# A change to a kernel

A Trainium2 kernel in raw Bass for eight cores. Each change is traced through the code before it is run; then its result is given, and at the end why.

## The inputs

From the reference program:

~~~python
D_MODEL = 1024
BATCH = 8
SEQ = 4096
DEPTH = 2
DEC_BATCH = 4
DEC_SEQ = 4096
PAST_LEN = 128
CHUNK = 128
A_HEADS = 4
A_HEAD_DIM = 128
A_WIDTH = A_HEADS * A_HEAD_DIM
B_WINDOWS = (2, 4, 8, 16)
B_GROUPS = len(B_WINDOWS)
B_GROUP_DIM = 128
B_WIDTH = B_GROUPS * B_GROUP_DIM
AB_IN = 2 * A_WIDTH + B_WIDTH
AB_OUT = A_WIDTH + B_WIDTH
C_WIDTH = D_MODEL
CONV_W = 3
D_FF = -(-8 * D_MODEL // (3 * 256)) * 256
N_AB_LAYERS = (DEPTH + 1) // 2
N_C_LAYERS = DEPTH // 2
EPS = 1e-6
kernel_name = "hybrid_gmlp_pool_shortconv_encoder"
def setup_inputs(seed: int = 0) -> dict:
    key = jax.random.key(seed)
    ks = jax.random.split(key, 17)
    f32 = jnp.float32
    nrm = lambda k, shape, scale: jax.random.normal(k, shape, f32) * scale
    return {
        "x_prompt": jax.random.normal(ks[0], (BATCH, SEQ, D_MODEL), f32),
        "x_sample": jax.random.normal(ks[1], (DEC_BATCH, DEC_SEQ, D_MODEL), f32),
        "norm_g": 1.0 + nrm(ks[2], (DEPTH, 4, D_MODEL), 0.02),
        "ab_w_in": nrm(ks[3], (N_AB_LAYERS, D_MODEL, AB_IN), D_MODEL ** -0.5),
        "ab_v_norm_g": 1.0 + nrm(ks[4], (N_AB_LAYERS, A_WIDTH), 0.02),
        "ab_w_spatial": nrm(ks[5], (N_AB_LAYERS, A_HEADS, CHUNK, CHUNK), CHUNK ** -0.5),
        "ab_b_spatial": 1.0 + nrm(ks[6], (N_AB_LAYERS, A_HEADS, CHUNK), 0.02),
        "ab_w_pool": nrm(ks[7], (N_AB_LAYERS, B_GROUPS, B_GROUP_DIM, B_GROUP_DIM), B_GROUP_DIM ** -0.5),
        "ab_pool_scale": 1.0 + nrm(ks[8], (N_AB_LAYERS, B_WIDTH), 0.02),
        "ab_w_out": nrm(ks[9], (N_AB_LAYERS, AB_OUT, D_MODEL), AB_OUT ** -0.5),
        "c_w_in": nrm(ks[10], (N_C_LAYERS, D_MODEL, 3 * C_WIDTH), D_MODEL ** -0.5),
        "c_conv_w": nrm(ks[11], (N_C_LAYERS, CONV_W, C_WIDTH), CONV_W ** -0.5),
        "c_w_out": nrm(ks[12], (N_C_LAYERS, C_WIDTH, D_MODEL), C_WIDTH ** -0.5),
        "ffn_w_gate": nrm(ks[13], (DEPTH, D_MODEL, D_FF), D_MODEL ** -0.5),
        "ffn_w_up": nrm(ks[14], (DEPTH, D_MODEL, D_FF), D_MODEL ** -0.5),
        "ffn_w_down": nrm(ks[15], (DEPTH, D_FF, D_MODEL), D_FF ** -0.5),
    }
~~~

## The kernel

This version passes the check below. Parts that the changes do not touch are left out, as marked.

~~~python
import contextlib
import numpy as np
import concourse.bass as bass
import concourse.mybir as mybir
from concourse.bass_utils import run_bass_kernel_spmd
F32 = mybir.dt.float32
BF16 = mybir.dt.bfloat16
AF = mybir.ActivationFunctionType
ALU = mybir.AluOpType
D = 1024
SEQ = 4096
DFF = 2816
NFF = 22
EPS = 1e-6
N_CORES = 8
FULL_TILES = [512] * 8
PART_TILES = [384, 512, 384, 384, 384]
TILE_T = FULL_TILES + PART_TILES
NT = len(TILE_T)
HALO_TILE = 8
SEG_FIRST = (0, 8)
SEG_LAST = (7, 12)
def tile_width(t):
    return TILE_T[t] + (160 if t == HALO_TILE else 16)
ZC0, UC0, VC0, O0, FF0, DN0, CC0, O1, FF1, DN1 = 0, 2, 4, 6, 10, 32, 40, 48, 52, 74
NSLAB = 82
SLAB_COLS = [2048] * 10 + [2048] * 22 + [2816] * 8 + [3072] * 8 + [2048] * 4 + [2048] * 22 + [2816] * 8
SLAB_OFF = [0]
# ... lines 29 to 34 stand in the diff
    k = w.shape[0]
    sub = w[:, cols].reshape(k // 128, 128, len(cols))
    return np.ascontiguousarray(sub.transpose(1, 0, 2)).reshape(128, -1)
# ... lines 38 to 41 left out
    for lo in (1024, 1280):
        parts.append(_pack_k(w_in, ar(lo, lo + 256)))
    for lo in (0, 256):
# ... lines 45 to 70 left out
C_CW = 68
# ... lines 72 to 113 left out
class Sig:
    def __init__(self, step=1):
        self.sem, self.step, self.count, self.value = None, step, 0, {}
    def tick(self, *key):
        self.count += self.step
        self.value[key] = self.count
        return self.step
    def at(self, *key):
        return self.value.get(key, 1)
    def has(self, *key):
        return key in self.value
class Count:
    def then_inc(self, sem, by):
        return self
    def wait_ge(self, sem, value):
        return self
# ... lines 130 to 133 left out
def advance(steps, k):
    for _ in range(k):
        if next(steps, "end") == "end":
            return
def finish_steps(steps):
    for _ in steps:
        pass
SIG_NAMES = ("group", "evac", "rstd", "square", "vn", "tap0", "fold", "xg", "sqsum", "scaled", "resid", "pooled",
             "stats", "shift", "mixed", "gated", "ffh", "cvprod", "conv1", "conv2", "convd", "edge", "cast", "setup",
# ... lines 143 to 149 stand in the diff
N1_SUMS = {(0, 0): 11, (0, 1): 13, (1, 0): 16, (1, 1): 18}
N1_PAIRS = [8, 9, 10, 11, 13, 14, 15, 16]
CHAIN_AT, PRE_SUMS, PRE_ROOT, XN_AT, XG_AT = 8, (15, 19), 19, 19, 21
# ... lines 153 to 178 left out
def build_nc():
    nc = bass.Bass("TRN2", target_bir_lowering=False)
    xin = [nc.dram_tensor(f"xin{t}", [128, 8 * tile_width(t)], F32, kind="ExternalInput").ap() for t in range(NT)]
# ... lines 182 to 185 left out
    ice_d = nc.dram_tensor("ice", [128, NT * 64], F32, kind="ExternalInput").ap()
    wbf = nc.dram_tensor("wbf", [SLAB_OFF[-1]], BF16).ap()
    width = lambda t: TILE_T[t] + int(t == HALO_TILE)
    x1d = [nc.dram_tensor(f"x1d{t}", [128, 8, width(t)], F32).ap() for t in range(NT)]
    x3d = [nc.dram_tensor(f"x3d{t}", [128, 8, TILE_T[t]], F32).ap() for t in range(NT)]
    g3d = [nc.dram_tensor(f"g3d{t}", [128, 8, TILE_T[t]], BF16).ap() for t in range(NT)]
    h0d = [nc.dram_tensor(f"h0d{t}", [128, NFF, width(t)], BF16).ap() for t in range(NT)]
    es = contextlib.ExitStack()
    def sb(name, shape, dt):
        return es.enter_context(nc.sbuf_tensor(name, shape, dt))
    with es:
        XW = 544
        XA = [sb(f"XA{s}", [128, 8, XW], F32) for s in range(2)]
        X2 = sb("X2", [128, 8, 512], F32)
        X = [XA[0], XA[1], X2]
# ... lines 201 to 212 stand in the diff
        TT = [sb(f"TT{r}", [128, 512], F32) for r in range(2)]
        CST = sb("CST", [128, NCST], F32)
        WSPB = sb("WSPB", [128, NWSP], BF16)
        ICE = [sb(f"ICE{i}", [128, 64], F32) for i in range(2)]
        ONES = sb("ONES", [128, 128], BF16)
        RS1 = sb("RS1", [128, XW], F32)
# ... lines 219 to 221 left out
        SQP = sb("SQP", [128, 8, 512], BF16)
# ... lines 223 to 227 left out
        EC = [sb(f"EC{s}", [128, 8, 6], F32) for s in range(2)]
        PL = [sb(f"PL{s}", [128, 8], F32) for s in range(2)]
        TMP = sb("TMP", [128, 5, 8], F32)
# ... lines 231 to 235 left out
        (group, evac, rstd, square, vn, tap0, fold, xg_ready, sqsum, scaled, resid, pooled, stats, shift, mixed, gated,
         ffh, cvprod, conv1, conv2, convd, edge, cast, setup, pedge, ends, pconst, ppart, pleft,
         halocol) = (S[name] for name in SIG_NAMES)
        dma_sem = lambda name: es.enter_context(nc.semaphore(name))
        cst_in, wsp_in = dma_sem("cst_in"), dma_sem("wsp_in")
        ice_in = [dma_sem(f"ice{i}") for i in range(2)]
        x_in = [[dma_sem(f"xi{a}{c}") for c in range(8)] for a in range(2)]
# ... lines 243 to 251 stand in the diff
        ring_in = [dma_sem(f"rg{i}") for i in range(NRS)]
        stage_in = [dma_sem(f"st{i}") for i in range(4)]
        wb_out = [dma_sem(f"wb{i}") for i in range(4)]
        cast_dma = [dma_sem(f"cv{g}") for g in range(len(CAST_GROUPS))]
        Hc = [ARENA[:, k * 256:(k + 1) * 256].bitcast(BF16) for k in range(NFF)]
        Zt = ARENA[:, 0:2304].rearrange("p (g w) -> p g w", g=4)
# ... lines 258 to 265 left out
        HPART = (0, 6, 12, 17, NFF)
# ... lines 267 to 271 left out
        CW = lambda k, c: CST[:, C_CW + k * 8 + c: C_CW + k * 8 + c + 1]
        CW8 = lambda k: CST[:, C_CW + k * 8: C_CW + k * 8 + 8]
        BSR = lambda h, n: CST[:, C_BS + 128 * h:C_BS + 128 * h + 128].unsqueeze(1).broadcast_to([128, n, 128])
        MASK = [CST[:, C_MASK + k:C_MASK + k + 1] for k in range(2)]
        nchunk = lambda t: TILE_T[t] // 128 + int(t == HALO_TILE)
        zparts = lambda t: [(0, TILE_T[t] + (32 if t == HALO_TILE else 16))] if TILE_T[t] < 500 else [(0, 264), (264, 528)]
# ... lines 278 to 297 stand in the diff
        n_first = [k for k in range(len(USES)) if first[k]]
        store_no = {USES[k][0]: i for i, k in enumerate(n_first)}
        stage_of, stage_uses = {}, [0] * 4
        rot = 0
        for k in n_first:
            cols = SLAB_COLS[USES[k][0]]
# ... lines 304 to 310 left out
        last_staged = (n_first[-1], 1)
# ... lines 312 to 327 left out
        def tensor_program(pe):
# ... lines 329 to 361 left out
            def post_sum(k, t, q):
                sums(SQ, q, oute(k, t), POST, post_freed[0], ("post", k, t))
                if q == 1:
                    post_freed[0] = ("post", k, t)
# ... lines 366 to 369 left out
            def zvu(n):
# ... lines 371 to 383 left out
                T = TILE_T[n]
# ... lines 385 to 422 left out
                                pe.wait_ge(xg_ready.sem, xg_ready.at("pre", 1, c, kc))
# ... lines 424 to 427 left out
            def mix(n):
                T = TILE_T[n]
# ... lines 430 to 442 left out
            def out_group(k, t, i, s3, col, nk, rhs):
                b = bank(("o", k, t, i), evac, "id", k, t, i)
                Te = oute(k, t)
                for kc in range(nk):
                    if i == 0:
                        if k == 0:
                            if kc < 4:
                                pe.wait_ge(pooled.sem, pooled.at(t, kc))
                                if pedge.has(t, kc):
                                    pe.wait_ge(pedge.sem, pedge.at(t, kc))
                            else:
                                pe.wait_ge(gated.sem, gated.at(t, kc - 4))
# ... lines 455 to 463 stand in the diff
                        else:
                            pe.wait_ge(ffh.sem, ffh.at(1, t, kc))
                    ins = pe.matmul(PS[:, b, 0:Te], s3[:, kc, col:col + 128], rhs(kc), start=kc == 0, stop=kc == nk - 1)
                ins.then_inc(group.sem, group.tick("o", k, t, i))
            def out(k, t):
                Te = oute(k, t)
                for i in range(8):
                    if k in (0, 2):
                        if i % 2 == 0:
                            s3 = slab_ready((O0 if k == 0 else O1) + i // 2, t).rearrange("p (k c) -> p k c", k=8)
                        if k == 0:
                            out_group(k, t, i, s3, i % 2 * 128, 8,
                                      lambda kc: Rt[:, kc, 0:Te] if kc < 4 else AB[kc - 4][:, 0:Te])
                        else:
                            out_group(k, t, i, s3, i % 2 * 128, 8, lambda kc: CB[t % 2][:, kc, 0:Te])
# ... lines 479 to 485 stand in the diff
                Te = width(t) if l == 0 else TILE_T[t]
                xg = XG[1 + t % 2] if l == 0 else XG[2 - 2 * (t % 2)]
                for f in range(NFF):
# ... lines 489 to 497 stand in the diff
                                            start=kc == 0, stop=kc == 7)
                        ins.then_inc(group.sem, group.tick("gp"[u], l, t, f))
# ... lines 500 to 513 left out
            def fold_pool():
                for s in range(4):
                    k = use_of[O0 + s, 0]
                    s3 = place[k].rearrange("p (k c) -> p k c", k=8)
                    pe.wait_ge(cast.sem, cast.at(k, 1))
# ... lines 519 to 561 left out
            for i, _ in enumerate(out(2, LAST)):
                if i == 0:
                    post_sum(2, LAST - 1, 1)
                if i == 7:
                    pre_sum(2, LAST - 1, 0)
                    pre_sum(2, LAST - 1, 1)
# ... lines 568 to 573 stand in the diff
                finish_steps(out(3, n))
            post_sum(3, LAST, 1)
        def scalar_program(act):
# ... lines 577 to 584 left out
            def root(out, src, n, key):
                act.activation(out=out, in_=src, func=AF.Ln, scale=1.0, bias=EPS).then_inc(rstd.sem, rstd.tick("ln", *key))
                act.wait_ge(rstd.sem, rstd.at("ln", *key))
                act.activation(out=out, in_=out, func=AF.Exp, scale=-0.5, bias=0.0).then_inc(rstd.sem, rstd.tick(*key))
            def n1(t):
                HW = tile_width(t) // 2
                for h in range(2):
                    sl = slice(h * HW, h * HW + HW)
                    for c in range(8):
                        if h == 0:
                            act.wait_ge(x_in[t % 2][c], 16 * (t // 2 + 1))
                        s = sq_slot(SQ, c, ("n1", t, h))
                        act.activation(out=s[:, 0:HW], in_=XA[t % 2][:, c, sl], func=AF.Square, scale=1.0, bias=0.0).then_inc(
# ... lines 598 to 604 left out
            def zvu(n):
                T = TILE_T[n]
# ... lines 607 to 614 left out
                for j in range(4):
# ... lines 616 to 619 left out
                    last = n != HALO_TILE and j % 2 == 1
# ... lines 621 to 672 left out
                        act.wait_ge(ends.sem, ends.at("ec", c, k - 2))
                    elif c > 0:
                        act.wait_ge(ends.sem, ends.at("ec", c - 1, 7))
# ... lines 676 to 717 left out
                        square.sem, square.tick("pre", k, t, c))
# ... lines 719 to 723 left out
                    act.wait_ge(xg_ready.sem, xg_ready.at("pre", *r2_last[0], 7))
# ... lines 725 to 739 left out
                            act.wait_ge(ends.sem, ends.at("ec", LAST, 7))
# ... lines 741 to 785 left out
            def conv_and_out(n):
                key = (1, n) if n < NT else (2, LAST - 2)
                ci = cin(n - 1, range(8))
# ... lines 789 to 841 left out
        def vector_program(dve):
# ... lines 843 to 854 left out
            def xn_out(t):
                W = tile_width(t)
# ... lines 857 to 870 left out
            def pool(n):
                T = TILE_T[n]
# ... lines 873 to 892 left out
                for g in range(4):
                    src = Pt if g % 2 == 0 else Qt
# ... lines 895 to 926 left out
            def mix(n):
                T = TILE_T[n]
                nj = T // 128
                for h in range(4):
# ... lines 931 to 940 left out
                    if n == HALO_TILE:
                        dve.scalar_tensor_tensor(out=fb[:, T:T + 1], in0=PS[:, b, T:T + 1], scalar=gv,
                                                 in1=CST[:, C_BSH + h:C_BSH + h + 1], op0=ALU.mult, op1=ALU.add).then_inc(
# ... lines 944 to 946 left out
                    if h == 0:
                        dve.wait_ge(pooled.sem, pooled.at(n, 3))
                        if pedge.has(n, 3):
                            dve.wait_ge(pedge.sem, pedge.at(n, 3))
                    dve.tensor_tensor(out=AB[h][:, 0:Te], in0=fb[:, 0:Te], in1=H[:, h, 0:Te], op=ALU.mult).then_inc(
                        gated.sem, gated.tick(n, h))
                    yield
            def scale(k, t, c):
# ... lines 955 to 958 left out
                dve.tensor_tensor(out=H[:, c, 0:Te], in0=H[:, c, 0:Te], in1=R1[:, 0:Te], op=ALU.mult).then_inc(
                    scaled.sem, scaled.tick(k, t, c))
            def add(k, t, c):
                Te = oute(k, t)
                dve.wait_ge(scaled.sem, scaled.at(k, t, c))
                if k == 0 and t == HALO_TILE and c == 0:
                    dve.tensor_copy(out=XA[t % 2][:, :, 8 + Te - 1:8 + Te], in_=XA[t % 2][:, :, Te + 23:Te + 24]).then_inc(
                        halocol.sem, halocol.tick(t))
# ... lines 967 to 974 stand in the diff
                pre = quads(SQP, ("pre", k, t), oute(k, t)) if k < 3 else iter(())
                for c in range(9):
# ... lines 977 to 986 left out
            def xg_out(k, t):
                Te = oute(k, t)
                xg = XG[1 + t % 2] if k == 0 else XG[0] if k == 1 else XG[1]
                for c in range(8):
                    if c == 0:
                        dve.wait_ge(rstd.sem, rstd.at("pre", k, t))
                        if k == 0 and t >= 2:
                            dve.wait_ge(group.sem, group.at("p", 0, t - 2, NFF - 1))
                        elif k == 1:
                            dve.wait_ge(group.sem, group.at("c", t - 1, 7, 0) if t else group.at("vlast", LAST))
                        elif k == 2 and t == 0:
                            dve.wait_ge(group.sem, group.at("p", 0, LAST, NFF - 1))
# ... lines 999 to 1002 left out
                                                 xg_ready.sem, xg_ready.tick("pre", k, t, c))
# ... lines 1004 to 1023 left out
            def cin(c, chunks):
                T, Te = TILE_T[c], width(c)
                last = chunks[-1]
                for k in [*chunks, last + 1]:
                    if k <= last:
# ... lines 1029 to 1033 left out
                            dve.wait_ge(ends.sem, ends.at("ec", c, k - 2))
                        elif c > 0:
                            dve.wait_ge(ends.sem, ends.at("ec", c - 1, 7))
                        dve.tensor_tensor(out=TT[r][:, 0:Te], in0=PS[:, bank_of.get(("c", c, k, 2), 2), 0:Te],
                                          in1=GC[:, 0:Te], op=ALU.mult).then_inc(cvprod.sem, cvprod.tick(c, k))
                        yield
                    if k > chunks[0]:
# ... lines 1041 to 1043 left out
                        dve.scalar_tensor_tensor(out=CV[r][:, 1:T - 1], in0=TT[r][:, 1:T - 1], scalar=CW(1, d),
                                                 in1=CV[r][:, 1:T - 1], op0=ALU.mult, op1=ALU.add).then_inc(
# ... lines 1046 to 1048 left out
                        dve.scalar_tensor_tensor(out=CV[r][:, 1:T - 1], in0=TT[r][:, 2:T], scalar=CW(2, d),
                                                 in1=CV[r][:, 1:T - 1], op0=ALU.mult, op1=ALU.add).then_inc(
# ... lines 1051 to 1054 left out
                        if d == 0:
                            if c >= 2:
                                dve.wait_ge(group.sem, group.at("o", 2, c - 2, 7))
                            elif c == 0:
                                dve.wait_ge(group.sem, group.at("o", 0, LAST, 7))
                            else:
                                for h in range(4):
                                    dve.wait_ge(h_out[h], 16 * h_stores(h, LAST))
# ... lines 1063 to 1081 stand in the diff
                    k = n_first[cast_done[0]]
                    if before[k] is not None:
                        dve.wait_ge(group.sem, group.at(*USES[before[k]][1]))
                        if first[before[k]]:
                            m = store_no[USES[before[k]][0]]
                            dve.wait_ge(wb_out[m % 4], 16 * (m // 4 + 1))
                    npc = stage_of[k, 0][3]
                    for i in range(npc):
                        h, m, w, _ = stage_of[k, i]
                        dve.wait_ge(stage_in[h], 16 * m)
                        dve.tensor_copy(out=place[k][:, i * w:i * w + w], in_=STG[h][:, 0:w]).then_inc(
                            cast.sem, cast.tick(k, i))
# ... lines 1094 to 1100 left out
            for n in range(NT + 1):
                fs = ffn(0, n - 1) if n > 0 else iter(range(NFF))
                if n < NT:
# ... lines 1104 to 1113 left out
                    pre, xg = quads(SQP, ("pre", 0, n), width(n)), xg_out(0, n)
# ... lines 1115 to 1117 left out
                for f, _ in enumerate(fs, OUT_AT):
# ... lines 1119 to 1127 left out
                    if f in (XN_AT, XN_AT + 1):
                        advance(xn, 4)
                    if n < NT and f == XG_AT:
                        finish_steps(xg)
            def conv_and_out(n):
                key = (1, n) if n < NT else (2, LAST - 2)
# ... lines 1134 to 1147 stand in the diff
                finish_steps(xg_out(*key))
            for n in range(NT):
                post = quads(SQ, ("post", 1, n), width(n))
# ... lines 1151 to 1176 left out
        def pool_program(pool):
            cast_next = [NDIRECT]
            def cast_dram(last):
                while cast_next[0] < last:
                    j = cast_next[0]
                    g = [i for i, (lo, hi) in enumerate(CAST_GROUPS) if lo <= j < hi][0]
                    lo, hi = SLAB_OFF[j], SLAB_OFF[j + 1]
                    pool.dma_start(out=wbf[lo:hi].rearrange("(p c) -> p c", p=128),
                                   in_=wsrc[lo:hi].rearrange("(p c) -> p c", p=128)).then_inc(cast_dma[g], 16)
                    cast_next[0] += 1
            def pool_edges(n):
                T = TILE_T[n]
                ic = ICE[n % 2]
                first_one = True
                for g in range(4):
                    src = Pt if g % 2 == 0 else Qt
                    for ed in range(2):
                        if n not in (SEG_FIRST if ed == 0 else SEG_LAST):
                            continue
                        if first_one:
                            pool.wait_ge(ice_in[n % 2], 16 * (n // 2 + 1))
# ... lines 1198 to 1201 left out
                        pool.tensor_tensor(out=EDG[:, k * 8:k * 8 + 8], in0=src[:, g, 8 + c0:16 + c0],
                                           in1=ic[:, g * 16 + ed * 8:g * 16 + ed * 8 + 8], op=ALU.mult).then_inc(
                                               ppart.sem, ppart.tick("edg", n, k))
                        pool.wait_ge(ppart.sem, ppart.at("edg", n, k))
                        pool.tensor_tensor(out=Rt[:, g, c0:c0 + 8], in0=EDG[:, k * 8:k * 8 + 8],
                                           in1=Zt[:, g, 8 + c0:16 + c0], op=ALU.subtract).then_inc(
                                               pedge.sem, pedge.tick(n, g))
            def end_columns(c, chunks):
                T = TILE_T[c]
                s = c % 2
                for k in chunks:
# ... lines 1213 to 1219 stand in the diff
                    if c == HALO_TILE:
                        pool.tensor_copy(out=HAL[:, k:k + 1], in_=TT[r][:, T:T + 1])
                    pool.wait_ge(evac.sem, evac.at("cB", c, k))
                    pool.tensor_copy(out=EC[s][:, k, 4:6], in_=GB[r][:, 0:T:T - 1]).then_inc(
                        ends.sem, ends.tick("ec", c, k))
            def edges(t):
                T = TILE_T[t]
                s = t % 2
                e = lambda k: EC[s][:, :, k]
                tm = lambda k: TMP[:, k, :]
                pool.wait_ge(ends.sem, ends.at("ec", t, 7))
                pool.tensor_tensor(out=tm(1), in0=e(0), in1=CW8(1), op=ALU.mult).then_inc(ppart.sem, ppart.tick(1, t))
                pool.tensor_tensor(out=tm(2), in0=e(1), in1=CW8(2), op=ALU.mult).then_inc(ppart.sem, ppart.tick(2, t))
                pool.wait_ge(ppart.sem, ppart.at(2, t))
                pool.tensor_tensor(out=tm(1), in0=tm(1), in1=tm(2), op=ALU.add).then_inc(ppart.sem, ppart.tick(3, t))
                pool.wait_ge(ppart.sem, ppart.at(3, t))
                if t not in SEG_FIRST or t == HALO_TILE:
                    if t == HALO_TILE:
                        pool.tensor_scalar(out=tm(3), in0=HAL[:, :], scalar1=MASK[0], scalar2=None, op0=ALU.mult).then_inc(
                            ppart.sem, ppart.tick(4, t))
                        pool.wait_ge(ppart.sem, ppart.at(4, t))
                        pool.tensor_tensor(out=tm(3), in0=tm(3), in1=CW8(0), op=ALU.mult).then_inc(
                            ppart.sem, ppart.tick(5, t))
                    else:
                        pool.tensor_tensor(out=tm(3), in0=EC[1 - s][:, :, 3], in1=CW8(0), op=ALU.mult).then_inc(
# ... lines 1245 to 1276 left out
                        ends.sem, ends.tick("last", t))
                else:
                    pool.tensor_copy(out=tm(4), in_=tm(1)).then_inc(ends.sem, ends.tick("last", t))
            pool.memset(ONES[:, :], 1.0 / D).then_inc(pconst.sem, pconst.tick("ones"))
            pool.wait_ge(cst_in, 16)
            def store_h(t, p):
                q = 11 * t + p
                pool.wait_ge(ffh.sem, ffh.at(0, t, 2 * p + 1))
                pool.dma_start(out=h0d[t][:, 2 * p:2 * p + 2, :], in_=HS[:, 2 * q % 8:2 * q % 8 + 2, 0:width(t)]).then_inc(
                    h_out[q % 4], 16)
            def store_x(k, t, h):
                pool.wait_ge(resid.sem, resid.at(k, t, 4 * h + 3))
                c = slice(4 * h, 4 * h + 4)
                if k == 0:
                    pool.dma_start(out=x1d[t][:, c, :], in_=XA[t % 2][:, c, 8:8 + width(t)]).then_inc(x1_out[t % 2][h], 16)
                elif k == 2:
                    pool.dma_start(out=x3d[t][:, c, :], in_=X[t % 3][:, c, 0:TILE_T[t]]).then_inc(x3_out[t % 3][h], 16)
                else:
                    pool.dma_start(out=yout[t].rearrange("p (c w) -> p c w", c=8)[:, c, :],
                                   in_=X[1 + t % 2][:, c, 0:TILE_T[t]]).then_inc(y_out[t % 2][h], 16)
            def store_g3(t, h):
                pool.wait_ge(xg_ready.sem, xg_ready.at("pre", 2, t, 4 * h + 3))
                c = slice(4 * h, 4 * h + 4)
                pool.dma_start(out=g3d[t][:, c, :], in_=XG[1][:, c, 0:TILE_T[t]]).then_inc(g3_out[h], 16)
            for n in range(NT + 1):
                if n < NT:
                    pool_edges(n)
# ... lines 1304 to 1311 stand in the diff
                if n < NT and n >= 3:
                    for h in range(2):
                        store_x(2, n - 3, h)
                    for h in range(2):
                        store_g3(n - 3, h)
# ... lines 1317 to 1322 stand in the diff
                    for h in range(2):
                        store_g3(n - 3, h)
# ... lines 1325 to 1331 left out
        load_no, loads_on = {}, [0] * NRS
        for k in range(len(USES)):
            if not first[k]:
                loads_on[k % NRS] += 1
# ... lines 1336 to 1394 stand in the diff
                    h, _, w, _ = stage_of[k, i]
                    if stage_prev[k, i] is not None:
                        sp.wait_ge(cast.sem, cast.at(*stage_prev[k, i]))
                    sp.dma_start(out=STG[h][:, 0:w], in_=flat(wsrc, j)[:, i * w:i * w + w]).then_inc(stage_in[h], 16)
            def store_slab(k):
                j = USES[k][0]
                m = store_no[j]
                if O0 <= j < FF0:
                    sp.wait_ge(fold.sem, fold.at(k, 1))
                sp.wait_ge(cast.sem, cast.at(k, stage_of[k, 0][3] - 1))
                if m >= 4:
                    sp.wait_ge(wb_out[m % 4], 16 * (m // 4))
# ... lines 1407 to 1412 stand in the diff
                        m = store_no[USES[before[k]][0]]
                        sp.wait_ge(wb_out[m % 4], 16 * (m // 4 + 1))
                if j < NDIRECT:
                    m = store_no[j]
                    sp.wait_ge(wb_out[m % 4], 16 * (m // 4 + 1))
                else:
                    g = [i for i, (lo, hi) in enumerate(CAST_GROUPS) if lo <= j < hi][0]
# ... lines 1420 to 1426 stand in the diff
                if first[k]:
                    stage(k)
                    waiting.append(k)
                    if len(waiting) > 2:
                        store_slab(waiting.pop(0))
                else:
                    while waiting:
                        store_slab(waiting.pop(0))
# ... lines 1435 to 1459 stand in the diff
        programs = (tensor_program, scalar_program, vector_program, pool_program, sync_program)
        for _ in range(2):
# ... lines 1462 to 1473 left out
def prepare_core_inputs(core, xall, inp, wsrc):
# ... lines 1475 to 1477 left out
    for t in range(NT):
        sq, off, T = tiles[t]
        W = tile_width(t)
# ... lines 1481 to 1491 left out
        for g in range(4):
            h = 2 ** g
            for ed in range(2):
                pos = off + (np.arange(8) if ed == 0 else T - 8 + np.arange(8))
# ... lines 1496 to 1515 left out
~~~

## The check

Each version is built for the chip and then run in the instruction-level simulator with its race detector on. The run must end, and the outputs must be finite and agree with the reference within bounds. A version can fail by a data race, a semaphore race, a deadlock, NaN or inf, wrong values, a read of memory that it has not written, or a refusal by the build. The simulator fills memory that was never written with NaN and refuses most reads of bytes that still belong to an earlier tile.

## Change 1, to the kernel above

~~~diff
--- before.py
+++ after.py
@@ -29,6 +29,7 @@
 for _u in SLAB_COLS:
     SLAB_OFF.append(SLAB_OFF[-1] + 128 * _u)
 CAST_GROUPS = [(32, 36), (36, 40), (40, 44), (44, 48), (48, 52), (52, 58), (58, 66), (66, 74), (74, 82)]
+CAST_A = 52
 NDIRECT = 32
 STAGE_COLS = 1024
 def _pack_k(w, cols):
@@ -143,7 +144,7 @@
              "pedge", "ends", "pconst", "ppart", "pleft", "halocol")
 OUT_GPOST = (1, 3, 5, 7)
 OUT_GPRE = (2, 4, 6, None)
-NRS = 12
+NRS = 16
 LAST = NT - 1
 MIX_AT, OUT_AT = 5, 7
 N1_SLOT = [8, 8, 9, 9, 10, 10, 11, 11, 13, 13, 13, 14, 14, 15, 15, 16, 16, 18]
@@ -201,12 +202,12 @@
         XG = [sb(f"XG{s}", [128, 8, XW], BF16) for s in range(3)]
         H = sb("H", [128, 8, 512], F32)
         ARENA = sb("ARENA", [128, 27 * 256], F32)
-        CB = [sb(f"CB{s}", [128, 8, 512], BF16) for s in range(2)]
+        CBB = sb("CB", [128, 16, 512], BF16)
+        CB = [CBB[:, 8 * s:8 * s + 8, :] for s in range(2)]
         Rt = CB[0][:, 0:4, :]
         VN = CB[0][:, 4:8, :]
         HS = CB[1]
-        NRP = 46
-        RING = sb("RG", [128, NRP * 256], BF16)
+        RING = sb("RG", [128, 46 * 256], BF16)
         GC = sb("GC0", [128, 512], F32)
         GB = [sb(f"GB{r}", [128, 512], F32) for r in range(2)]
         CV = [sb(f"CV{r}", [128, 512], F32) for r in range(2)]
@@ -243,9 +244,9 @@
         x1_out = [[dma_sem(f"xo{a}{h}") for h in range(2)] for a in range(2)]
         x1_in = [[dma_sem(f"x1{a}{h}") for h in range(2)] for a in range(3)]
         x3_out = [[dma_sem(f"x3o{a}{h}") for h in range(2)] for a in range(3)]
-        x3_in = [dma_sem(f"x3i{a}") for a in range(2)]
+        x3_in = [[dma_sem(f"x3i{a}{h}") for h in range(2)] for a in range(2)]
         g3_out = [dma_sem(f"g3o{h}") for h in range(2)]
-        g3_in = [dma_sem(f"g3i{a}") for a in range(2)]
+        g3_in = [[dma_sem(f"g3i{a}{h}") for h in range(2)] for a in range(2)]
         h_out = [dma_sem(f"ho{a}") for a in range(4)]
         h_in = [dma_sem(f"hi{a}") for a in range(4)]
         y_out = [[dma_sem(f"y{a}{h}") for h in range(2)] for a in range(2)]
@@ -278,20 +279,36 @@
         zlast = lambda t: len(zparts(t)) - 1
         oute = lambda k, t: width(t) if k < 2 else TILE_T[t]
         USES = ring_plan()
-        place, before, first = [], [], []
-        pos, owner, seen = 0, {}, set()
-        for k, (j, _) in enumerate(USES):
+        flat_x = lambda x, n: x[:, :, :].rearrange("p a b -> p (a b)").bitcast(BF16)[:, 0:256 * n]
+        AREA = {"RG": (RING[:, :], 46), "X2": (flat_x(X2, 32), 32), "XA0": (flat_x(XA[0], 34), 34),
+                "CB": (CBB[:, :, :].rearrange("p a b -> p (a b)"), 32),
+                "XG2": (XG[2][:, :, :].rearrange("p a b -> p (a b)"), 17)}
+        def areas(j, t):
+            if j < DN0:
+                return ("RG", "X2") if (t >= 2 if j < FF0 else t >= 1) else ("RG",)
+            if j < FF1:
+                return ("RG", "XG2") if t < LAST - (j >= O1) else ("RG",)
+            return ("RG", "CB", "XA0") if t >= 1 else ("RG", "CB")
+        place, before, first, lies_in = [], [], [], []
+        area, pos, owner, seen = "RG", 0, {}, set()
+        for k, (j, key) in enumerate(USES):
             n = SLAB_COLS[j] // 256
-            if pos + n > NRP:
-                pos = 0
-            olds = [owner[p] for p in range(pos, pos + n) if p in owner]
+            allowed = areas(j, key[2] if key[0] in "opg" else key[1])
+            if area not in allowed:
+                area, pos = "RG", 0
+            while pos + n > AREA[area][1]:
+                area, pos = allowed[(allowed.index(area) + 1) % len(allowed)], 0
+            pages = [(area, p) for p in range(pos, pos + n)]
+            olds = [owner[p] for p in pages if p in owner]
             before.append(max(olds) if olds else None)
-            for p in range(pos, pos + n):
+            for p in pages:
                 owner[p] = k
-            place.append(RING[:, pos * 256:pos * 256 + SLAB_COLS[j]])
+            place.append(AREA[area][0][:, pos * 256:(pos + n) * 256])
+            lies_in.append(area)
             first.append(j < NDIRECT and j not in seen)
             seen.add(j)
             pos += n
+        last_in = {a: max(k for k in range(len(USES)) if lies_in[k] == a) for a in AREA}
         use_of = {}
         for k, (j, key) in enumerate(USES):
             use_of[j, key[2] if key[0] in "opg" else key[1]] = k
@@ -455,9 +472,9 @@
                         elif k == 2:
                             if kc == 0:
                                 pe.wait_ge(ends.sem, ends.at("last", t))
-                                if edge.has(t):
-                                    pe.wait_ge(edge.sem, edge.at(t))
                             pe.wait_ge(convd.sem, convd.at(t, kc))
+                            if edge.has(t, kc):
+                                pe.wait_ge(edge.sem, edge.at(t, kc))
                         elif k == 1:
                             if kc in HPART:
                                 pe.wait_ge(h_in[HPART.index(kc)], 16 * (t + 1))
@@ -479,7 +496,7 @@
                     else:
                         s3 = slab_ready((DN0 if k == 1 else DN1) + i, t).rearrange("p (k c) -> p k c", k=NFF)
                         out_group(k, t, i, s3, 0, NFF, lambda kc: Hc[kc][:, 0:Te])
-                    if i == 5:
+                    if i == 5 and (k, t) != (2, LAST):
                         post_sum(k, t, 0)
                     yield
             def ffn(l, t):
@@ -489,9 +506,9 @@
                     s3 = slab_ready((FF0 if l == 0 else FF1) + f, t).rearrange("p (k c) -> p k c", k=8)
                     for u in range(2):
                         b = bank(("gp"[u], l, t, f), *((ffh, l, t, f) if u else (evac, "silu", l, t, f)))
-                        if l == 1 and f == 0 and u == 0:
-                            pe.wait_ge(g3_in[t % 2], 16 * (t // 2 + 1))
                         for kc in range(8):
+                            if l == 1 and f == 0 and u == 0 and kc % 4 == 0:
+                                pe.wait_ge(g3_in[t % 2][kc // 4], 16 * (t // 2 + 1))
                             if l == 0 and f == 0 and u == 0:
                                 pe.wait_ge(xg_ready.sem, xg_ready.at("pre", 0, t, kc))
                             ins = pe.matmul(PS[:, b, 0:Te], s3[:, kc, u * 128:u * 128 + 128], xg[:, kc, 0:Te],
@@ -568,6 +585,8 @@
             for n in range(NT):
                 for f, _ in enumerate(ffn(1, n)):
                     if f == 0:
+                        if n == 0:
+                            post_sum(2, LAST, 0)
                         post_sum(*((3, n - 1) if n else (2, LAST)), 1)
                     if n == 0 and f in (6, 10):
                         pre_sum(2, LAST, (f - 6) // 4)
@@ -967,8 +986,8 @@
                     dve.wait_ge(halocol.sem, halocol.at(t))
                 if k == 1 and c % 4 == 0:
                     dve.wait_ge(x1_in[t % 3][c // 4], 16 * (t // 3 + 1))
-                if k == 3 and c == 0:
-                    dve.wait_ge(x3_in[t % 2], 16 * (t // 2 + 1))
+                if k == 3 and c % 4 == 0:
+                    dve.wait_ge(x3_in[t % 2][c // 4], 16 * (t // 2 + 1))
                 dve.tensor_tensor(out=x_now(k, t, c), in0=x_now(k, t, c), in1=H[:, c, 0:Te], op=ALU.add).then_inc(
                     resid.sem, resid.tick(k, t, c))
             def chain(k, t):
@@ -1063,19 +1082,18 @@
                         dve.tensor_tensor(out=CB[c % 2][:, d, 1:T - 1], in0=GB[r][:, 1:T - 1], in1=CV[r][:, 1:T - 1],
                                           op=ALU.mult).then_inc(convd.sem, convd.tick(c, d))
                         yield
-            def edge_before(t):
-                s, sp_ = t % 2, 1 - t % 2
+            def edge_before(t, k):
+                last = 1 - t % 2
                 Tp = TILE_T[t - 1]
-                tm = TMP[:, 0, :]
-                dve.wait_ge(ends.sem, ends.at("ec", t, 7))
-                dve.tensor_tensor(out=tm, in0=EC[s][:, :, 0], in1=CW8(2), op=ALU.mult).then_inc(
-                    edge.sem, edge.tick("a", t))
-                dve.wait_ge(edge.sem, edge.at("a", t))
-                dve.wait_ge(ends.sem, ends.at("last", t - 1))
-                dve.tensor_tensor(out=tm, in0=tm, in1=PL[sp_][:, :], op=ALU.add).then_inc(edge.sem, edge.tick("b", t))
-                dve.wait_ge(edge.sem, edge.at("b", t))
-                dve.tensor_tensor(out=CB[sp_][:, :, Tp - 1], in0=tm, in1=EC[sp_][:, :, 5], op=ALU.mult).then_inc(
-                    edge.sem, edge.tick(t - 1))
+                if k == 0:
+                    dve.wait_ge(ends.sem, ends.at("last", t - 1))
+                dve.wait_ge(cvprod.sem, cvprod.at(t, k))
+                dve.scalar_tensor_tensor(out=TMP[:, 0, k:k + 1], in0=TT[k % 2][:, 0:1], scalar=CW(2, k),
+                                         in1=PL[last][:, k:k + 1], op0=ALU.mult, op1=ALU.add).then_inc(
+                                             edge.sem, edge.tick("sum", t, k))
+                dve.wait_ge(edge.sem, edge.at("sum", t, k))
+                dve.tensor_tensor(out=CB[last][:, k, Tp - 1:Tp], in0=TMP[:, 0, k:k + 1], in1=EC[last][:, k, 5:6],
+                                  op=ALU.mult).then_inc(edge.sem, edge.tick(t - 1, k))
             cast_done = [0]
             def cast_to(slab):
                 while cast_done[0] < len(n_first) and USES[n_first[cast_done[0]]][0] < min(slab, NDIRECT):
@@ -1134,14 +1152,16 @@
                 ci = cin(n - 1, range(8))
                 pre = quads(SQP, ("pre", *key), oute(*key))
                 for k in range(8):
-                    advance(ci, 4 if k else 1)
+                    advance(ci, 1)
+                    if n - 1 not in SEG_FIRST:
+                        edge_before(n - 1, k)
+                    if k > 0:
+                        advance(ci, 3)
                     scale(*key, k)
                     add(*key, k)
                     if k in (2, 4, 6):
                         advance(pre, 1)
                 finish_steps(ci)
-                if n - 1 not in SEG_FIRST:
-                    edge_before(n - 1)
                 finish_steps(pre)
                 if n >= 2:
                     finish_steps(quads(SQ, ("post", 2, n - 2), TILE_T[n - 2]))
@@ -1213,7 +1233,7 @@
                     r = k % 2
                     pool.wait_ge(cvprod.sem, cvprod.at(c, k))
                     if k == 0 and c >= 2:
-                        pool.wait_ge(edge.sem, edge.at(c - 2) if edge.has(c - 2) else 1)
+                        pool.wait_ge(edge.sem, edge.at(c - 2, 7) if edge.has(c - 2, 7) else 1)
                         pool.wait_ge(ppart.sem, ppart.at("done", c - 1))
                     pool.tensor_copy(out=EC[s][:, k, 0:2], in_=TT[r][:, 0:2])
                     pool.tensor_copy(out=EC[s][:, k, 2:4], in_=TT[r][:, T - 2:T])
@@ -1304,8 +1324,8 @@
                 for p in range(11):
                     if n > 0:
                         store_h(n - 1, p)
-                    if n >= 2 and p % 2 == 1:
-                        cast_dram(min(NDIRECT + 5 * (n - 2) + p // 2 + 1, NSLAB))
+                    if n >= 2 and p in (2, 7):
+                        cast_dram(min(NDIRECT + 2 * (n - 2) + p // 5 + 1, CAST_A))
                     if n < NT and p in (6, 8):
                         store_x(0, n, (p - 6) // 2)
             for n in range(NT + 2):
@@ -1317,6 +1337,8 @@
                 if 1 <= n <= NT:
                     end_columns(n - 1, range(8))
                     edges(n - 1)
+                    if n >= 2:
+                        cast_dram(min(CAST_A + 3 * (n - 1), NSLAB))
                 if n >= NT:
                     for h in range(2):
                         store_x(2, n - 3, h)
@@ -1336,59 +1358,59 @@
                 load_no[k] = loads_on[k % NRS]
         flat = lambda t, j: t[SLAB_OFF[j]:SLAB_OFF[j + 1]].rearrange("(p c) -> p c", p=128)
         def sync_program(sp):
-            def load_x(t):
+            def load_x(t, c):
                 W = tile_width(t)
-                src = xin[t].rearrange("p (c w) -> p c w", c=8)
-                for c in range(8):
-                    if t >= 2 and c % 4 == 0:
-                        sp.wait_ge(x1_out[t % 2][c // 4], 16 * (t // 2))
-                        if c == 0:
-                            sp.wait_ge(xg_ready.sem, xg_ready.at("pre", 0, t - 2, 7))
-                    sp.dma_start(out=XA[t % 2][:, c, 0:W], in_=src[:, c, :]).then_inc(x_in[t % 2][c], 16)
-                if t >= 2 and t - 2 in SEG_FIRST + SEG_LAST:
-                    sp.wait_ge(pedge.sem, pedge.at(t - 2, 3))
-                sp.dma_start(out=ICE[t % 2][:, :], in_=ice_d[:, t * 64:t * 64 + 64]).then_inc(ice_in[t % 2], 16)
-            def load_x1(t):
-                for h in range(2):
-                    c = slice(4 * h, 4 * h + 4)
-                    sp.wait_ge(x1_out[t % 2][h], 16 * (t // 2 + 1))
-                    if t >= 3:
-                        sp.wait_ge(x3_out[t % 3][h], 16 * (t // 3))
-                        sp.wait_ge(xg_ready.sem, xg_ready.at("pre", 2, t - 3, 4 * h + 3))
-                    elif t == 2:
-                        sp.wait_ge(cast.sem, cast.at(*last_staged))
-                    else:
-                        u = LAST - t
-                        sp.wait_ge(x1_out[t][h], 16 * (u // 2 + 1))
-                        sp.wait_ge(xg_ready.sem, xg_ready.at("pre", 0, u, 7))
-                    sp.dma_start(out=X[t % 3][:, c, 0:width(t)], in_=x1d[t][:, c, :]).then_inc(x1_in[t % 3][h], 16)
-            def load_h(t):
+                if t >= 2:
+                    sp.wait_ge(x1_out[t % 2][c // 4], 16 * (t // 2))
+                    if c == 0:
+                        sp.wait_ge(xg_ready.sem, xg_ready.at("pre", 0, t - 2, 7))
+                sp.dma_start(out=XA[t % 2][:, c, 0:W], in_=xin[t].rearrange("p (c w) -> p c w", c=8)[:, c, :]).then_inc(
+                    x_in[t % 2][c], 16)
+                if c == 7:
+                    if t >= 2 and t - 2 in SEG_FIRST + SEG_LAST:
+                        sp.wait_ge(pedge.sem, pedge.at(t - 2, 3))
+                    sp.dma_start(out=ICE[t % 2][:, :], in_=ice_d[:, t * 64:t * 64 + 64]).then_inc(ice_in[t % 2], 16)
+            def load_x1(t, h):
+                c = slice(4 * h, 4 * h + 4)
+                sp.wait_ge(x1_out[t % 2][h], 16 * (t // 2 + 1))
+                if t >= 3:
+                    sp.wait_ge(x3_out[t % 3][h], 16 * (t // 3))
+                    sp.wait_ge(xg_ready.sem, xg_ready.at("pre", 2, t - 3, 4 * h + 3))
+                elif t == 2:
+                    sp.wait_ge(group.sem, group.at(*USES[last_in["X2"]][1]))
+                else:
+                    u = LAST - t
+                    sp.wait_ge(x1_out[t][h], 16 * (u // 2 + 1))
+                    sp.wait_ge(xg_ready.sem, xg_ready.at("pre", 0, u, 7))
+                sp.dma_start(out=X[t % 3][:, c, 0:width(t)], in_=x1d[t][:, c, :]).then_inc(x1_in[t % 3][h], 16)
+            def load_h(t, q):
                 sp.wait_ge(group.sem, group.at("o", 1, t - 1, 7) if t else group.at("o", 0, LAST, 7))
                 for h in range(4):
                     sp.wait_ge(h_out[h], 16 * h_stores(h, t))
-                for q in range(4):
-                    lo, hi = HPART[q], HPART[q + 1]
-                    sp.dma_start(out=ARENA[:, lo * 256:hi * 256].bitcast(BF16).rearrange("p (f w) -> p f w", w=512)[
-                        :, :, 0:width(t)], in_=h0d[t][:, lo:hi, :]).then_inc(h_in[q], 16)
-            def load_g3(t):
+                lo, hi = HPART[q], HPART[q + 1]
+                sp.dma_start(out=ARENA[:, lo * 256:hi * 256].bitcast(BF16).rearrange("p (f w) -> p f w", w=512)[
+                    :, :, 0:width(t)], in_=h0d[t][:, lo:hi, :]).then_inc(h_in[q], 16)
+            def load_g3(t, h):
+                c = slice(4 * h, 4 * h + 4)
                 if t >= 2:
                     sp.wait_ge(group.sem, group.at("p", 1, t - 2, NFF - 1))
+                elif t == 1:
+                    sp.wait_ge(group.sem, group.at("c", LAST, 7, 0))
                 else:
-                    sp.wait_ge(group.sem, group.at("c", LAST, 7, 0) if t else group.at("p", 0, LAST - 1, NFF - 1))
-                for h in range(2):
-                    sp.wait_ge(g3_out[h], 16 * (t + 1))
-                sp.dma_start(out=XG[2 - 2 * (t % 2)][:, :, 0:TILE_T[t]], in_=g3d[t][:, :, :]).then_inc(g3_in[t % 2], 16)
-            def load_x3(t):
+                    sp.wait_ge(group.sem, group.at(*USES[last_in["XG2"]][1]))
+                sp.wait_ge(g3_out[h], 16 * (t + 1))
+                sp.dma_start(out=XG[2 - 2 * (t % 2)][:, c, 0:TILE_T[t]], in_=g3d[t][:, c, :]).then_inc(
+                    g3_in[t % 2][h], 16)
+            def load_x3(t, h):
+                c = slice(4 * h, 4 * h + 4)
                 u = LAST - 2 + t
-                for h in range(2):
-                    sp.wait_ge(x3_out[t % 3][h], 16 * (t // 3 + 1))
-                    if t >= 2:
-                        sp.wait_ge(y_out[t % 2][h], 16 * (t // 2))
-                    else:
-                        sp.wait_ge(x3_out[u % 3][h], 16 * (u // 3 + 1))
-                if t < 2:
+                sp.wait_ge(x3_out[t % 3][h], 16 * (t // 3 + 1))
+                if t >= 2:
+                    sp.wait_ge(y_out[t % 2][h], 16 * (t // 2))
+                else:
+                    sp.wait_ge(x3_out[u % 3][h], 16 * (u // 3 + 1))
                     sp.wait_ge(xg_ready.sem, xg_ready.at("pre", 2, u, 7))
-                sp.dma_start(out=X[1 + t % 2][:, :, 0:TILE_T[t]], in_=x3d[t][:, :, :]).then_inc(x3_in[t % 2], 16)
+                sp.dma_start(out=X[1 + t % 2][:, c, 0:TILE_T[t]], in_=x3d[t][:, c, :]).then_inc(x3_in[t % 2][h], 16)
             def stage(k):
                 j = USES[k][0]
                 for i in range(stage_of[k, 0][3]):
@@ -1407,6 +1429,16 @@
                 sp.dma_start(out=flat(wbf, j), in_=place[k]).then_inc(wb_out[m % 4], 16)
             def load(k):
                 j = USES[k][0]
+                if lies_in[k] == "X2":
+                    sp.wait_ge(cast.sem, cast.at(*last_staged))
+                elif lies_in[k] == "XG2":
+                    sp.wait_ge(group.sem, group.at("p", 0, LAST - 1, NFF - 1))
+                elif lies_in[k] == "CB":
+                    sp.wait_ge(group.sem, group.at("o", 2, LAST, 7))
+                elif lies_in[k] == "XA0":
+                    sp.wait_ge(xg_ready.sem, xg_ready.at("pre", 2, LAST, 7))
+                    for h in range(2):
+                        sp.wait_ge(x3_out[LAST % 3][h], 16 * (LAST // 3 + 1))
                 if before[k] is not None:
                     sp.wait_ge(group.sem, group.at(*USES[before[k]][1]))
                     if first[before[k]]:
@@ -1420,7 +1452,8 @@
                     sp.wait_ge(cast_dma[g], 16 * (CAST_GROUPS[g][1] - CAST_GROUPS[g][0]))
                 sp.dma_start(out=place[k], in_=flat(wbf, j)).then_inc(ring_in[k % NRS], 16)
             sp.dma_start(out=CST[:, :], in_=cst_d[:, :]).then_inc(cst_in, 16)
-            load_x(0)
+            for c in range(8):
+                load_x(0, c)
             sp.dma_start(out=WSPF[:, 0:NWSP], in_=wsp_d[:, :]).then_inc(wsp_in, 16)
             waiting = []
             for k in range(len(USES)):
@@ -1435,25 +1468,31 @@
                     load(k)
                 j, key = USES[k]
                 t = key[2] if key[0] in "opg" else key[1]
-                if j == O0 + 3 and t < LAST:
-                    load_x(t + 1)
-                if j == FF0 + 14 and t == LAST:
-                    load_x1(1)
-                    load_x1(2)
-                    load_h(0)
-                    load_x1(0)
-                if j == DN0 + 3 and t == 1:
-                    load_h(1)
-                if j == CC0 + 1 and t + 1 >= 3 and t < LAST:
-                    load_x1(t + 1)
-                if j == CC0 + 2 and t == LAST:
-                    load_g3(0)
-                if j == CC0 + 3 and t + 2 < NT:
-                    load_h(t + 2)
-                if j == FF1 + 12:
-                    load_x3(t)
-                    if t < LAST:
-                        load_g3(t + 1)
+                if FF0 + 3 <= j < FF0 + 7 and t + 2 < NT:
+                    load_x(t + 2, j - FF0 - 3)
+                if O0 <= j < O0 + 4 and t < LAST:
+                    if t == 0:
+                        load_x(1, j - O0)
+                    load_x(t + 1, j - O0 + 4)
+                if t == LAST and FF0 + 9 <= j < FF0 + 13:
+                    load_h(0, j - FF0 - 9)
+                if t == LAST and j in (FF0 + 14, FF0 + 16):
+                    load_x1(0, (j - FF0 - 14) // 2)
+                if t == 0 and DN0 <= j < CC0 and j % 2 == 1:
+                    load_x1(1 + (j - DN0) // 4, (j - DN0) // 2 % 2)
+                if t == 1 and j == DN0 + 3:
+                    for q in range(4):
+                        load_h(1, q)
+                if j in (CC0 + 1, CC0 + 2) and 2 <= t < LAST:
+                    load_x1(t + 1, j - CC0 - 1)
+                if CC0 + 4 <= j < O1 and t + 2 < NT:
+                    load_h(t + 2, j - CC0 - 4)
+                if t == LAST and j in (CC0 + 5, CC0 + 6):
+                    load_g3(0, j - CC0 - 5)
+                if j in (FF1 + 8, FF1 + 12):
+                    load_x3(t, (j - FF1 - 8) // 4)
+                if j in (FF1 + 10, FF1 + 14) and t < LAST:
+                    load_g3(t + 1, (j - FF1 - 10) // 4)
             for a in range(2):
                 for h in range(2):
                     sp.wait_ge(y_out[a][h], 16 * ((NT + 1 - a) // 2))
~~~

### Trace

1. Hunks in order.
 - `CAST_A = 52`; `NRS` 12→16 (ring semaphores).
 - `CBB` of 16×512 bf16, with `CB[0]` and `CB[1]` as slices of it; `RING` keeps 46 pages.
 - `x3_in` and `g3_in` split by half.
 - Slabs placed in areas RG, X2, CB, XA0 and XG2; `last_in`.
 - PE waits per-chunk `edge.at(t, kc)`; `post_sum(2, LAST, 0)` moved into `ffn(1, 0)`; `g3_in` waited per half.
 - `add` waits `x3_in` per half.
 - `edge_before(t, k)` per chunk (TT, PL, EC, TMP row 0, CB last column), called after the first `advance(ci, 1)`.
 - Pool waits `edge.at(c - 2, 7)`; `cast_dram` re-paced.
 - SP load functions split and moved; area waits added in `load`.

2. Area sizes, in pages of 256 bf16. X2: 8·512 fp32 = 8192 bf16 = 32. XA0: 8·544 fp32 = 8704 bf16 = 34. CB: 16·512 = 32. XG2: 8·544 = 17. All match `AREA`. `CBB` equals the two old buffers, so SBUF does not grow. Semaphores grow by 4+2+2; with 30 names and the printed arrays the total is about 121, under the 256 the Trainium skill gives.

3. Can two loads on one `ring_in[k % 16]` be in flight together? The skill warns that a shared DMA semaphore can be filled by a later transfer. Live slabs: phase 1 RG 5 + X2 4 = 9; phase 2 at most 5+2; phase 3 with 8-page slabs 5+4+4 = 13. Load k+16 therefore comes behind a `before` or area wait that follows the use of slab k. Entering CB carries a recent wait too. This closes.

4. Who else owns each area?
 - X2: FF0 from t=1 and j<FF0 from t=2; `load` waits `cast.at(*last_staged)`. `load_x1(2)` waits the group of `last_in["X2"]`.
 - XG2: `XG[1 + t % 2]` is last XG[2] at tile 11, and `load` waits `group.at("p", 0, LAST - 1, NFF - 1)`.
 - CB: waits `("o", 2, LAST, 7)`, the last PE read.
 - XA0: tile 12 uses X[12 % 3] = X[0]; `load` waits `xg_ready` for it and `x3_out[0][h]` ≥ 16·5, the stores of tiles 0, 3, 6, 9 and 12. `load_x3` uses only X[1] and X[2].
 Each owner is closed.

5. Can `load_g3(0, h)` at CC0+5 of LAST wait for a slab that SP has not issued? `last_in["XG2"]` may be an O1 slab of tile 10. The DVE pairs `(2, LAST - 2)` with the convolution of tile 12 in the place of `(1, n)`. The old `load_h(t + 2)` at CC0+3 of tile t waited `("o", 1, t + 1, 7)`, so in that order the out groups come before CC0. O1 of tile 10 then precedes CC0 of LAST. `ring_plan` is not printed, but the passing wait fixes the analogous order, and the exclusion of tile 11 for j ≥ O1 agrees.

6. `load_h`: CC0+4..7 give q = 0..3 for tile t+2, with the same waits, later than before and still ahead of DN0 of t+2. `load_h(0, q)` at FF0+9..12 of LAST waits out(0, LAST), which lies in the previous trip. `load_x1` at t=0: j = 33, 35, 37, 39 give (1,0), (1,1), (2,0), (2,1). `load_x1(2)` waits for ffn(0, LAST), whose slabs are all issued by then. No cycle.

7. `load_x`: FF0+3..6 of t load chunks 0..3 of t+2; O0..O0+3 of t+1 load chunks 4..7. Chunk 0 waits `xg_ready.at("pre", 0, t, 7)`. Chunks 4..7 have no such wait but follow on the same SP queue, since out starts at slot 7 (`OUT_AT`) and FF0+6 is earlier. `load_x(1)` goes at O0.. of tile 0 with no wait. Every tile's eight chunks and its ICE load appear once.

8. Can the wait at FF0+3, t=0 starve the staging? SP has then staged FF0+3 but not FF0+4, and waits for xg(0,0) and `x1_out[0][0]`. With five slabs in RG, FF0+4 takes O0+3's pages, and FF0+5 cannot be cast before FF0+0 is used. A cycle needs DVE to call `cast_to` past FF0+3 before `finish_steps(xg)` of tile 0. Those call sites are left out. Nothing printed shows it; this remains open as a possibility.

9. `edge_before(t, k)`, t=1, k=0: `advance(ci, 1)` writes TT[0], with `cvprod.tick(1, 0)`; the DVE waits it, then reads column 0 times CW(2,0) plus PL[0]. PL[0] is covered by `ends.at("last", 0)`. EC[0][:, 0, 5] was copied before that tick on pool. The sum is waited through `edge` before the multiply; the skill does not count the DRAIN that follows every DVE op as a read-after-write guard. At k=7 TT[1] is still chunk 7. The following `advance(ci, 3)` completes the old four steps. Tiles 0 and 8 are skipped, as before.

10. Does the earlier wait for "last" deadlock? edges(t-1) is in pool trip n = t. `cin(t)` from k=2 already waited `ends.at("ec", t, 0)`, which pool issues after that. No cycle. Reuse of EC and PL by c: pool waits `edge.at(c - 2, 7)`, the last increment of `edge_before(c - 1, ·)`. TMP row 0 belongs to DVE alone.

11. PE reads column T-1 of CB chunk kc after `edge.at(t, kc)`; other chunks' columns have their own waits. The write of column Tp-1 follows the wait on out(2, c-2) in `cin`. Operands are [128,1] SBUF fp32, with a bf16 output, and legal.

12. Casts: phase 1 trips n=2 reach 33 and 34, n=11 reaches 51 and 52. Phase 2: n=2 reaches 55, n=11 reaches 82. Groups up to 52 serve DN0, CC0 and O1; the FF1 and DN1 groups fill before tile 13's trip. Before the casts of a group are issued, Pool waits nothing that depends on the loads of that group.

13. Halves: `g3_in[t % 2][kc // 4]` and `x3_in[t % 2][c // 4]` each get one 16 per tile of that parity; the next load waits p(1, t-2) or `y_out`. The moved `post_sum(2, LAST, 0)` still precedes q=1 directly, after f=0 as q=1 already did.

14. Weighing: no certain fault is found. The only open question is the staging order of step 8, which would be a hang. The riskiest new access is a slab DMA into XG2 or X2 under live tiles, and the group waits on `last_in` and ("p", 0, LAST-1) close it. The forecast is a pass.

Verdict before the run: it passes the check (chance of passing: 77 in 100).

### Result

The version passed the check. It also gave the right result on a Trainium2 chip.

## Why change 1 passed

A near version deadlocked:

~~~text
DeadlockException: Deadlock detected!
simulate(): machine quiescent with 5 timeline(s) still parked — deadlock:
  Core 0: PE waits for SP, SP waits for PE.
  Core 0: PE is stuck at I-9410 (EventSemaphore, just before kernel.py:483): hi2 (Sem182) is 16 and must be >= 32. SP I-43686 (DMACopy, kernel.py:1391) would add 16, but comes 8 instructions after I-43678, where SP is stuck; 11 more instructions would add to it.
  Core 0: SP is stuck at I-43678 (EventSemaphore, just before kernel.py:1453): s_group (Sem100) is 1042 and must be >= 1043. PE I-9421 (Matmult, kernel.py:483) would add 1, but comes 11 instructions after I-9410, where PE is stuck; 1316 more instructions would add to it.
[cut]
~~~

From that version to this one:

~~~diff
--- before.py
+++ after.py
@@ -288,5 +288,5 @@
                 return ("RG", "X2") if (t >= 2 if j < FF0 else t >= 1) else ("RG",)
             if j < FF1:
-                return ("RG", "XG2") if t < LAST else ("RG",)
+                return ("RG", "XG2") if t < LAST - (j >= O1) else ("RG",)
             return ("RG", "CB", "XA0") if t >= 1 else ("RG", "CB")
         place, before, first, lies_in = [], [], [], []
@@ -1481,6 +1481,7 @@
                 if t == 0 and DN0 <= j < CC0 and j % 2 == 1:
                     load_x1(1 + (j - DN0) // 4, (j - DN0) // 2 % 2)
-                if t == 1 and DN0 + 3 <= j < DN0 + 7:
-                    load_h(1, j - DN0 - 3)
+                if t == 1 and j == DN0 + 3:
+                    for q in range(4):
+                        load_h(1, q)
                 if j in (CC0 + 1, CC0 + 2) and 2 <= t < LAST:
                     load_x1(t + 1, j - CC0 - 1)
~~~

The place most easily broken is SP's queue in the second phase: a load that a PE group needs must not stand behind a slab load that waits for that group. A down slab has 2816 columns, 11 pages. RG's 46 pages hold four and XG2's 17 hold one, so the sixth in a row takes the pages of the first. For tile 1, `load` of DN0+5 waits for the group `("o", 1, 1, 0)`, which used DN0+0.

That group runs over all 22 chunks, and at each `kc in HPART` PE waits for `h_in[...]` at `16 * (t + 1)`, which is 32. So all four parts of tile 1 must be issued before DN0+5. The line `if t == 1 and j == DN0 + 3:` with `for q in range(4):` does that. The other changed line, in `areas`, bars XG2 only to the O1 slabs of tile 11, so it leaves tile 1's slabs where they were.

The near version issued part q at DN0+3+q, so part 2 came after the load of DN0+5. Its message shows this. PE waits for hi2, now 16, to reach 32; SP waits for s_group 1043. I-43686 is 8 instructions after I-43678: the cast wait, the slab copy, the group wait, four `h_out` waits, then the copy itself. I-9421 ends PE's group: ten matmuls and one more wait after I-9410.

The deciding rule, that each engine runs its queue in order, is shown by the message.

The trace in hindsight. The forecast was right. No printed line proves a step false, but two statements are loose. Step 8's "FF0+4 takes O0+3's pages" is not shown: it needs the slab order of `ring_plan`, which is left out, and the Z, U and V slabs of tile 1 may come between. Step 12's "tile 13's trip" can only mean trip n = 13, since the tiles end at 12.

The verdict rested mainly on steps 4 and 14, the owners of the lent areas. The deciding place was not visited: step 6 follows `load_h` at CC0+4..7 and FF0+9..12, but leaves out `load_h(1, q)` at DN0+3, and no step sets it against the five down slabs that fit. Step 3's "at most 5+2" did not lead to that count.

Step 8's doubt about staging is settled for the simulator, and the chip run also ended with the right result. Steps 5 and 7 rested on `ring_plan`, which is left out, and step 5's order was a guess from older waits; step 8's call sites are left out too.

To carry over. When a change splits a load into parts spread between slab loads on one queue, count how many slabs fit, and check that every part needed by the first group is issued before the slab load that waits for that group.
